# A change to a kernel

A Trainium2 kernel in raw Bass. Each change is traced through the code before it is run; then its result is given, and at the end why.

## The inputs

From the reference program:

~~~python
D_MODEL = 1024
BATCH = 1
SEQ = 512
DEPTH = 1
HEAD_DIM = 128
MIX_WIDTH = D_MODEL
GDN_WIDTH = MIX_WIDTH // 2
RET_WIDTH = MIX_WIDTH - GDN_WIDTH
GDN_HEADS = GDN_WIDTH // HEAD_DIM
RET_HEADS = RET_WIDTH // HEAD_DIM
SHORT_CONV = 4
FFN_CONV = 3
D_FF = ((8 * D_MODEL // 3 + 255) // 256) * 256
CHUNK = 64
RET_ROPE_BASE = 10000.0
EPS = 1e-6
IN_SPLITS = (GDN_WIDTH, GDN_WIDTH, GDN_WIDTH, GDN_WIDTH, GDN_HEADS, GDN_HEADS,
             RET_WIDTH, RET_WIDTH, RET_WIDTH, RET_WIDTH)
IN_COLS = 4 * GDN_WIDTH + 2 * GDN_HEADS + 4 * RET_WIDTH
DEPTH_2 = 2
HEAD_DIM_2 = 64
Q_HEADS = 8
KV_HEADS = 2
GROUP = Q_HEADS // KV_HEADS
ATTN_WIDTH = Q_HEADS * HEAD_DIM_2
KV_WIDTH = KV_HEADS * HEAD_DIM_2
WINDOW = 128
BLOCK = 128
POOL_WIDTH = D_MODEL - ATTN_WIDTH
POOL_WINDOWS = (2, 4, 8, 16)
POOL_GROUPS = len(POOL_WINDOWS)
POOL_GC = POOL_WIDTH // POOL_GROUPS
EVEN_IN = ATTN_WIDTH + 2 * KV_WIDTH + ATTN_WIDTH + POOL_WIDTH + POOL_WIDTH
CONV_WIDTH = D_MODEL
CONV_K = 31
def setup_inputs(seed=0):
    out = dict(first_inputs(seed))
    for name, value in second_inputs(seed + 1).items():
        if name != "x":
            out[name + "_2"] = value
    return out
def setup_inputs(seed=0):
    import zlib
    import numpy as np
    out = dict(_drawn_inputs(seed))
    spreads = {}
    factors = {'gdn_norm_w': 4.504, 'mlp_norm_w': 2.939, 'a_sinks_2': 3.802, 'c_ln_b_2': 4.766}
    for name, (base, spread) in spreads.items():
        noise = np.random.default_rng([zlib.crc32(name.encode()), seed]).standard_normal(out[name].shape)
        drawn = base * np.exp(spread * noise) if base else spread * noise
        out[name] = __import__('jax').numpy.asarray(drawn.astype(out[name].dtype))
    for name, factor in factors.items():
        out[name] = (out[name] * factor).astype(out[name].dtype)
    return out
~~~

## The kernel

This version passes the check below. Parts that the changes do not touch are left out, as marked.

~~~python
import math
from contextlib import ExitStack
import numpy as np
import concourse.bass as bass
from concourse import mybir
P = 128
S = 512
D = 1024
KT = D // P
NB = S // P
H = 4
GW = H * P
# ... lines 13 to 31 left out
MUL, ADD, SUB = ALU.mult, ALU.add, ALU.subtract
# ... lines 33 to 90 left out
def build(nc, a, const, out):
    ctx = ExitStack()
    with ctx:
        base = (nc.sbuf_base + 31) // 32 * 32
        def at(name, shape, dt, off):
            return nc.alloc_sbuf_tensor_at(name, shape, dt, offset=base + off)
        def sem(name):
            return ctx.enter_context(nc.semaphore(name))
        RAW = at("raw", [P, 2, KT, 256], F32, 0)
        WH = at("w_hi", [P, 4, 4, P], F32R, 16384)
        WL = at("w_lo", [P, 4, 4, P], F32R, 24576)
        XA = at("x_a", [P, KT, 2, S], F32R, 32768)
        AR = 65536
        G = 204800
        IDENT = at("ident", [P, P], F32, G)
        ONES = at("ones", [P, P], F32, G + 512)
        RSTD = at("rstd", [P, S], F32, G + 1024)
        ACC = at("acc", [P, S], F32, G + 3072)
        PAR = at("params", [P, NPAR], F32, G + 5120)
        VEC = PAR[:, 0:NVEC]
        GCW = PAR[:, 88:136].rearrange("p (i t) -> p i t", i=4)
        MCW = PAR[:, 136:268].rearrange("p (i t) -> p i t", i=3)
        DCW = PAR[:, 272:520].rearrange("p (i t) -> p i t", i=CK)
        RCOL = at("rstd_col", [P, NB], F32, G + 7200)
        CB = at("const_bias", [P, 4], F32, G + 7232)
        KQ = at("kq", [P, H, 2, S], F32, AR)
        V = at("v", [P, H, S], F32, AR + 16384)
        RV = at("ret_v", [P, H, NB, P], F32, AR + 24576)
        XT = at("x_t", [P, KT, S], F32, AR + 16384)
        GT = at("gates", [P, 8, S], F32, AR + 32768)
        M = at("m", [P, NB * H, P], F32, AR + 32768)
        T = at("t", [P, NB * H, P], F32, AR + 40960)
        TT = at("tt", [P, NB * H, P], F32, AR + 49152)
# ... lines 124 to 130 stand in the diff
        VB = at("vb", [P, H, P], F32, AR + 81920)
        KB = at("kb", [P, H, P], F32, AR + 83968)
        KD = at("kd", [P, H, P], F32, AR + 86016)
        NW = at("nw", [P, H, P], F32, AR + 88064)
        UU = at("uu", [P, H, P], F32, AR + 90112)
        QD = at("qd", [P, H, P], F32, AR + 92160)
        ST8 = at("state", [P, H, P], F32, AR + 94208)
        CS = at("cos_sin", [P, 2, S], F32, AR + 96256)
        DR = at("ret_decay", [P, H, S], F32, AR + 100352)
        RQ = at("rq", [P, 2, S], F32, AR + 108544)
        RK = at("rk", [P, 2, S], F32, AR + 112640)
        RS = at("ret_s", [P, 2, S], F32, AR + 116736)
        SC = at("scratch", [P, 4, S], F32, AR + 124960)
        MASK = at("masks", [P, 3 * P + 6 * 64], F32, AR + 133152)
        AB = at("ab", [16, S], F32, AR + 136224)
        ABR = at("ab_raw", [P, KT, 8], F32, AR + 138272)
        SM = at("small", [P, 12, 16], F32, G + 7264)
        ABW = at("ab_hi_lo", [P, KT, 16], F32R, AR + 116736)
        ABT = SM[:, 0:2, :].rearrange("p a b -> p (a b)").rearrange("p (c e) -> p c e", e=8)
        UPPER = MASK[:, 0:P]
        LOWER = MASK[:, P:2 * P]
        BLOCK = MASK[:, 2 * P:3 * P]
        EYEB = MASK[:, 3 * P:3 * P + BK]
        BLOCK32 = MASK[:, 3 * P + BK:3 * P + BK + 32]
        DQ = at("blocks_cut", [P, NB * H, 32], F32, AR + 73728)
        DH = at("blocks_half", [P, NB * H, 16], F32, AR + 73728 + 2048)
        DB = at("blocks", [P, NB * H, BK], F32, AR + 73728 + 3072)
        XD = at("blocks_inv", [P, NB * H, BK], F32, AR + 73728 + 4096)
        XS = at("row_spread", [P, NB * H, BK], F32, AR + 73728 + 5120)
        XP = at("row_product", [P, NB * H, BK], F32, AR + 73728 + 6144)
        GG = SM[:, 2, :]
# ... lines 162 to 216 left out
        PS = ctx.enter_context(nc.psum_tensor("ps", [P, 8, S], F32))
        MX = PS[:, 4:8, :]
        MEAN = CT[:, 0, :]
        RPOST = PS[:, 6, :]
        YT = (PS[:, 5, :], PS[:, 7, :])
        DSUM = SQ3[:, 0, :]
        SSUM = SQ3[:, 1, :]
        LOGVAR = LSQ[:, 0, :]
        OFFSUM = PS[:, 7, :]
        RLN = PS[:, 6, :]
        raw_in = [sem("raw_in0"), sem("raw_in1")]
        w_hi, w_lo = sem("w_hi_ready"), sem("w_lo_ready")
        half_done = sem("half_done")
        bank_free = sem("bank_free")
        op_src, op_hi, op_lo = sem("op_src"), sem("op_hi"), sem("op_lo")
        sq_ready, acc_done = sem("sq_ready"), sem("acc_done")
        sqw_ready, accw_done = sem("weighted_sq_ready"), sem("weighted_acc_done")
        pre0_mean, pre0_rstd = sem("pre0_mean_ready"), sem("pre0_rstd_ready")
        stat_filled, rstd_ready = sem("stat_filled"), sem("rstd_ready")
        dchain, achain, gchain = sem("dve_step"), sem("act_step"), sem("pool_step")
        x_in = [sem("x_in%d" % k) for k in range(KT)]
        first_in = [sem("first_weights_in0"), sem("first_weights_in1")]
        par_in, taps_in = sem("norm_weights_in"), sem("conv_taps_in")
        dr_in, out_done = sem("ret_decay_in"), sem("out_done")
        c2_in, x2_in, ali_in = sem("const2_in"), sem("x2_in"), sem("alibi_in")
        ident_in = sem("ident_in")
        head_in, head_hi, head_lo = sem("head_weights_in"), sem("head_hi_ready"), sem("head_lo_ready")
        ones_ready = sem("ones_ready")
        conv_ready, silu_done = sem("gdn_conv_ready"), sem("gdn_silu_done")
# ... lines 246 to 252 stand in the diff
        dmm_ready, dexp, dt_ready = sem("dmm_ready"), sem("decay_exp"), sem("dt_ready")
        g_filled, m_ready, qk_filled = sem("g_filled"), sem("m_ready"), sem("qk_filled")
        qkt_ready, t2_ready = sem("qkt_ready"), sem("t2_ready")
        blocks_cut = sem("blocks_cut")
        tt_filled, tt_ready = sem("tt_filled"), sem("tt_ready")
        xp_filled, xs_ready = sem("xp_filled"), sem("xs_ready")
        txp_filled, upd_done = sem("txp_filled"), sem("upd_done")
        t_filled, t_taken = sem("t_filled"), sem("t_taken")
        rot_ready = sem("ret_rotated")
        rs_filled, rs_ready = sem("ret_s_filled"), sem("ret_s_ready")
        ro_filled, ro_ready = sem("ret_o_filled"), sem("ret_o_ready")
        rsq_ready, rssq_filled, rr_ready = sem("ret_sq"), sem("ret_ssq_filled"), sem("ret_rstd")
        tok_filled, tokv_ready, tokk_ready = sem("tok_filled"), sem("tok_v_ready"), sem("tok_k_ready")
        nw_filled, nw_ready = sem("nw_filled"), sem("nw_ready")
        u_filled, u_ready = sem("u_filled"), sem("u_ready")
        qd_ready = sem("qd_ready")
        so_filled, o_ready, s_ready = sem("so_filled"), sem("gdn_o_ready"), sem("state_ready")
        gate_done, head_gated = sem("gate_silu"), sem("head_gated")
        ff_conv, ff_silu = sem("ff_conv"), sem("ff_silu")
        sc_filled, sc_ready, p_exp, p_ready = (sem("scores_filled"), sem("scores_max"),
                                               sem("probs_exp"), sem("probs_ready"))
        pt_filled, pt_ready = sem("pt_filled"), sem("pt_ready")
        ov_filled, ov_taken = sem("att_o_filled"), sem("att_o_taken")
        pool_ready, py_filled, py_taken = sem("pooled_ready"), sem("pool_y_filled"), sem("pool_y_taken")
        ff_prod, ff_hi, ff_lo = sem("ff_product"), sem("ff_hi"), sem("ff_lo")
        sig_done = sem("sigmoid_done")
        tap_rounded, tap_parts = sem("tap_hi_ready"), sem("tap_parts_ready")
        tapw_ready, glu_ready = sem("tap_weights_ready"), sem("glu_ready")
        g_hi, g_lo = sem("glu_hi_ready"), sem("glu_lo_ready")
# ... lines 282 to 293 left out
        def f32(ap):
            return ap.bitcast(F32)
# ... lines 296 to 299 left out
        def _(sp):
# ... lines 301 to 331 left out
            sp.dma_start(ALD[:, 0:4], a["gdn_a_log"][0].rearrange("(a n) -> a n", a=1)
                         .broadcast_to([P, 4])).then_inc(c2_in, 16)
            sp.dma_start(ALD[:, 4:8], a["gdn_dt_bias"][0].rearrange("(a n) -> a n", a=1)
                         .broadcast_to([P, 4])).then_inc(c2_in, 16)
# ... lines 336 to 370 left out
            for p in range(U5 // 2, U6 // 2):
# ... lines 372 to 381 left out
                if j == 1:
# ... lines 383 to 387 left out
                    sp.dma_start(SINK[:, :], a["a_sinks_2"][0].rearrange("(a n) -> a n", a=1)
                                 .broadcast_to([P, QH])).then_inc(ali_in, 16)
# ... lines 390 to 399 left out
            for p in range(U7 // 2, U7 // 2 + 8):
# ... lines 401 to 406 left out
                if j == 2:
                    sp.wait_ge(op_src, 32)
                    sp.dma_start(WPOST[:, :], a["post_norm_2"][1:2, :].broadcast_to([P, D])) \
# ... lines 410 to 446 left out
        def _(gp):
            def split_lo(n, later=0):
                gp.wait_ge(w_hi, later + n + 1)
                nc.gpsimd.tensor_tensor(ring_half(WL, n), raw_half(n), f32(ring_half(WH, n)), SUB) \
# ... lines 451 to 454 left out
            nc.gpsimd.memset(ONES[:, :], 1.0).then_inc(ones_ready, 1)
# ... lines 456 to 458 left out
            for k, hi, lo in ((0, head_hi, head_lo), (2, w_hi, w_lo)):
                for n in range(2):
                    gp.wait_ge(hi, n + 1)
                    nc.gpsimd.tensor_tensor(WL[:, n, k:k + 2, :], RAW[:, 0, k:k + 2, n * P:(n + 1) * P],
                                            f32(WH[:, n, k:k + 2, :]), SUB).then_inc(lo, 1)
# ... lines 464 to 467 left out
            nc.gpsimd.tensor_tensor(LB[:, :, :], LOWER.unsqueeze(1).broadcast_to([P, 16, P]),
                                    BETA.unsqueeze(2).broadcast_to([P, 16, P]), MUL).then_inc(lb_ready, 1)
# ... lines 470 to 479 left out
            def tap_parts_made():
# ... lines 481 to 491 left out
                nc.gpsimd.tensor_tensor(DCWL[:, 1:32, :], DCW[:, :, :], f32(DCWH[:, 1:32, :]), SUB) \
                    .then_inc(tap_parts, 1)
                gp.wait_ge(tap_parts, 9)
            def tap_weights(k, parts=(0, 1)):
# ... lines 496 to 502 left out
                for part in parts:
                    taps = (DCWH, DCWL)[part]
                    w = TW0[:, part, :, :] if k == 0 else TW[:, k % 4, part, :, :]
                    nc.gpsimd.tensor_tensor(w.rearrange("p j (q c) -> p (j q) c", c=32),
                                            EYE32[:, :].unsqueeze(1).broadcast_to([P, 32, 32]),
                                            f32(taps[:, :, k]).unsqueeze(2).broadcast_to([P, 32, 32]), MUL) \
# ... lines 509 to 520 left out
        def _(act):
# ... lines 522 to 526 left out
            def step(ins):
                steps[0] += 1
                ins.then_inc(achain, 1)
                act.wait_ge(achain, steps[0])
            def split_hi(n, i=None):
# ... lines 532 to 536 left out
                elif i is None:
# ... lines 538 to 542 left out
                nc.scalar.activation(ring_half(WH, n), raw_half(n), ACT.Copy).then_inc(w_hi, 1)
# ... lines 544 to 552 left out
            def operand_hi(src, dst, scale):
                nc.scalar.activation(dst, src, ACT.Copy, scale=scale).then_inc(op_hi, 1)
            def square(st, k, src, dst):
                if k >= 2:
                    act.wait_ge(acc_done, squares_before(st) + k - 1)
                nc.scalar.activation(dst, src, ACT.Square).then_inc(sq_ready, 1)
# ... lines 559 to 580 left out
            for n in range(2):
                nc.scalar.activation(WH[:, n, 0:2, :], RAW[:, 0, 0:2, n * P:(n + 1) * P], ACT.Copy) \
# ... lines 583 to 586 left out
            for n in range(2):
                nc.scalar.activation(WH[:, n, 2:4, :], RAW[:, 0, 2:4, n * P:(n + 1) * P], ACT.Copy) \
# ... lines 589 to 606 left out
            def tile_silu(u):
                act.wait_ge(conv_ready, u + 1)
                d = KQ[:, u % 4, u // 4, :] if u < 8 else V[:, u - 8, :]
                nc.scalar.activation(d, d, ACT.Silu).then_inc(silu_done, 1)
            def values(c):
                act.wait_ge(tok_filled, 2 * c + 2)
                for h in range(H):
                    nc.scalar.activation(VB[:, h, :], PS[:, 5, h * P:(h + 1) * P], ACT.Copy,
                                         scale=BETA[:, 4 * c + h:4 * c + h + 1]).then_inc(tokv_ready, 1)
            def new_values(c):
                act.wait_ge(u_filled, c + 1)
                nc.scalar.activation(UU[:, :, :], PS[:, 7, :].rearrange("p (h v) -> p h v", h=H), ACT.Copy) \
                    .then_inc(u_ready, 1)
            def outputs(c):
                act.wait_ge(so_filled, 2 * c + 1)
                nc.scalar.activation(KQ[:, :, 1, c * P:(c + 1) * P],
                                     PS[:, 6, :].rearrange("p (h i) -> p h i", h=H), ACT.Copy) \
                    .then_inc(o_ready, 1)
            def weights_t(c):
                act.wait_ge(nw_filled, c)
                nc.scalar.activation(NW[:, :, :], PS[:, 6, :].rearrange("p (h c) -> p h c", h=H), ACT.Copy) \
                    .then_inc(nw_ready, 1)
            def inverse_columns(l):
                s = 1 << l
                for c in range(NB):
                    act.wait_ge(t_filled, 4 * (l - FIRST_LEVEL - 1) + c + 1)
                    t_, ps = (x.rearrange("p h (b two s) -> p h b two s", two=2, s=s)[:, :, :, 0, :]
                              for x in (T[:, 4 * c:4 * c + 4, :],
                                        PS[:, 4 + c, :].rearrange("p (h i) -> p h i", h=H)))
                    nc.scalar.activation(t_, ps, ACT.Copy).then_inc(t_taken, 1)
            def ret_out(h):
                act.wait_ge(ro_filled, h + 1)
                nc.scalar.activation(RV[:, h, :, :].rearrange("p b i -> p (b i)"), PS[:, 6, :], ACT.Copy) \
                    .then_inc(ro_ready, 1)
            def ret_norm(r):
                table(LN_EXP_SET)
                act.wait_ge(rssq_filled, r + 1)
                rr = RR[:, 2 * r:2 * r + 2, :]
                step(nc.scalar.activation(rr, MX[:, 0:2, :], ACT.Ln, bias=CB[:, 0:1], scale=1.0 / P))
                nc.scalar.activation(rr, rr, ACT.Exp, scale=-0.5).then_inc(rr_ready, 1)
            def ret_operand(h):
                act.wait_ge(op_src, h + 1)
                operand_hi(RV[:, h, :, :].rearrange("p b i -> p (b i)"), XA[:, h, 0, :], 1.0)
            for u in range(U1, U2):
                if u == 15:
                    split_hi(34)
                else:
# ... lines 654 to 662 stand in the diff
                    act.wait_ge(sp_in, 1)
                    step(nc.scalar.activation(SPM, SPM, ACT.Exp))
                    step(nc.scalar.activation(SPM, SPM, ACT.Ln, bias=CB[:, 2:3]))
                    step(nc.scalar.activation(ALD[:, 0:4], ALD[:, 0:4], ACT.Exp))
                    nc.scalar.activation(SPB, SPB, ACT.Exp, scale=-1.0).then_inc(sp_done, 1)
# ... lines 668 to 674 stand in the diff
                    step(nc.scalar.activation(R4[:, :, :], MX, ACT.Ln, bias=CB[:, 0:1]))
                    nc.scalar.activation(R4[:, :, :], R4[:, :, :], ACT.Exp, scale=-0.5, bias=CB[:, 1:2]) \
                        .then_inc(r4_ready, 1)
                if u == 14:
                    act.wait_ge(gc_ready, 1)
                    nc.scalar.activation(EGC, GC, ACT.Exp).then_inc(eb_ready, 1)
                    act.wait_ge(gcb_filled, 1)
                    nc.scalar.activation(EB[:, :, :].rearrange("p a i -> p (a i)"),
                                         MX.rearrange("p b s -> p (b s)"), ACT.Exp).then_inc(eb_ready, 1)
                    split_hi(33)
                    act.wait_ge(dmm_ready, 1)
                    nc.scalar.activation(T[:, :, :], T[:, :, :], ACT.Exp).then_inc(dexp, 1)
                    act.wait_ge(dmm_ready, 2)
                    nc.scalar.activation(M[:, :, :], M[:, :, :], ACT.Exp, scale=-1.0).then_inc(dexp, 1)
                if u == 16:
                    act.wait_ge(c2_in, 80)
                    act.wait_ge(m_ready, 1)
                    for r in range(0, P, 32):
                        nc.scalar.activation(DQ[r:r + 32, :, :], M[r:r + 32, :, r:r + 32], ACT.Copy) \
                            .then_inc(blocks_cut, 1)
                    nc.scalar.activation(XD[:, :, :], EYEB.unsqueeze(1).broadcast_to([P, 16, BK]), ACT.Copy) \
                        .then_inc(blocks_cut, 1)
                if u in LEVEL_AT and u > T_AT:
                    inverse_columns(LEVEL_AT[u])
                if u in RET_GAP:
                    ret_out(RET_GAP.index(u))
                if u == T_AT - 1:
                    act.wait_ge(tt_filled, 1)
                    nc.scalar.activation(TT[:, :, :].rearrange("p a i -> p (a i)"),
                                         MX.rearrange("p b s -> p (b s)"), ACT.Copy).then_inc(tt_ready, 1)
                if u == 24:
                    values(0)
                if u == 25:
                    act.wait_ge(ro_ready, 4)
                    nc.scalar.activation(RR[:, :, :], RV[:, :, :, :].rearrange("p h b i -> p h (b i)"),
                                         ACT.Square).then_inc(rsq_ready, 1)
# ... lines 711 to 730 left out
                if u == 31:
# ... lines 732 to 741 left out
                    for h in range(H):
                        nc.scalar.activation(RR[:, h, :], KQ[:, h, 1, :], ACT.Square).then_inc(rsq_ready, 1)
# ... lines 744 to 752 left out
            def head_operand(h):
                act.wait_ge(op_src, 4 + h + 1)
                operand_hi(KQ[:, h, 1, :], XA[:, 4 + h, 0, :], 1.0)
# ... lines 756 to 780 left out
            def gate_and_product(j, n):
# ... lines 782 to 784 left out
                else:
                    act.wait_ge(ff_prod, n + (j - 1))
                    nc.scalar.activation(ACTS[:, bass.ds(n + (j - 2), 1), 0, :]
                                         .rearrange("p a s -> p (a s)"), PRODF[:, j - 2, :], ACT.Copy) \
# ... lines 789 to 802 left out
            def from_down(k):
# ... lines 804 to 808 left out
                nc.scalar.activation(SQW[:, k % 2, :], RES[:, k, :], ACT.Square, scale=vec("final_norm_w", k)) \
# ... lines 810 to 840 left out
            for u in range(U5, U6):
# ... lines 842 to 850 left out
                if j == 0:
                    act.wait_ge(vt_filled, 1)
                    nc.scalar.activation(VS[:, :, :], PS[:, 7, :].rearrange("p (b d) -> p b d", b=NB),
                                         ACT.Copy).then_inc(vt_ready, 1)
                if 2 <= j <= 9:
                    act.wait_ge(pt_filled, j - 1)
                    lo = 1 if j - 2 < 2 else 0
                    nc.scalar.activation(PTS[:, :, lo:2, :],
                                         PS[:, 6:8, :].rearrange("p b (t w i) -> p (b t) w i", t=2, w=2)
                                         [:, :, lo:2, :], ACT.Copy).then_inc(pt_ready, 1)
                if 1 <= j <= 8:
                    probs(j - 1)
                if 2 <= j <= 9:
                    b, tp = (j - 2) // 2, (j - 2) % 2
                    act.wait_ge(ov_filled, j - 1)
                    nc.scalar.activation(MIXF[:, 2 * tp:2 * tp + 2, b * P:(b + 1) * P],
                                         PS[:, 6, 0:256].rearrange("p (t i) -> p t i", t=2),
                                         ACT.Copy).then_inc(ov_taken, 1)
                if j >= 0:
                    split_second(u)
                if j == 9:
                    act.wait_ge(py_filled, 1)
                    for g in range(4):
                        nc.scalar.activation(PL[:, g, :], MX[:, g, :], ACT.Copy,
# ... lines 875 to 894 left out
            for u in range(U6, U7):
                splits(u)
                k = u - U6
                if k == 1:
                    nc.scalar.activation(DCWH[:, 1:32, :], DCW[:, :, :], ACT.Copy).then_inc(tap_rounded, 1)
# ... lines 900 to 908 left out
            for k in range(KT):
# ... lines 910 to 916 left out
                nc.scalar.activation(SQ5[:, k, :], RES[:, k, :], ACT.Square).then_inc(sq_ready, 1)
            def gated(k):
# ... lines 919 to 925 left out
                nc.scalar.activation(GH[:, k % 2, HEAD:], GLU[:, k % 2, :], ACT.Copy).then_inc(g_hi, 1)
# ... lines 927 to 929 left out
            def last_phase(k):
                act.wait_ge(cv_filled, k + 1)
                for r in range(4):
                    nc.scalar.activation(CV[32 * r:32 * r + 32, k, :], PS[96:128, 4 + r, :], ACT.Copy) \
                        .then_inc(cv_copied, 1)
            def ln_square(k):
# ... lines 936 to 938 left out
                nc.scalar.activation(LSQ[:, k % 2, :], CV[:, k, :], ACT.Square).then_inc(lsq_ready, 1)
# ... lines 940 to 978 left out
            def x_by_token(k):
                act.wait_ge(rest_filled, k + 1)
                nc.scalar.activation(REST[:, :, k * P:(k + 1) * P],
                                     PS[:, REST_BANK[k], :].rearrange("p (b f) -> p b f", b=NB),
                                     ACT.Copy).then_inc(rest_taken, 1)
# ... lines 984 to 992 left out
            def square_by_token(g, b):
# ... lines 994 to 999 left out
                nc.scalar.activation(CT[:, b % 2, :], PS[:, (M8 + b) % 4, :], ACT.Square,
# ... lines 1001 to 1021 left out
        def _(dve):
# ... lines 1023 to 1025 left out
            def step(ins):
                steps[0] += 1
                ins.then_inc(dchain, 1)
                dve.wait_ge(dchain, steps[0] if late[0] is None else late[0] + steps[0])
            def tile_done(u):
                dve.wait_ge(half_done, halves_when_done(u))
            def operand_lo(f, src, dst_lo, dst_hi, scale=1.0):
                dve.wait_ge(op_hi, f + 1)
                v.scalar_tensor_tensor(out=dst_lo, in0=src, scalar=scale, in1=f32(dst_hi), op0=MUL, op1=SUB) \
# ... lines 1035 to 1044 left out
            def lastdim(ap):
                return ap.unsqueeze(2).broadcast_to([P, 16, P])
# ... lines 1047 to 1063 left out
            def conv_tile(u):
                t = {0: 4, 1: 0, 2: 8}[u // 4] + u % 4
                d = KQ[:, u % 4, u // 4, :] if u < 8 else V[:, u - 8, :]
# ... lines 1067 to 1093 left out
            def level(l):
# ... lines 1095 to 1104 left out
                mask = MASK[0:i1, 3 * P + 64 * l:3 * P + 64 * (l + 1)].rearrange("p (b s) -> p b s", s=s) \
                    .unsqueeze(1).broadcast_to([i1, H, 64 // s, s])
# ... lines 1107 to 1109 left out
                for c in range(NB):
                    dve.wait_ge(txp_filled, n + c + 1)
                    u_ = half(TT[0:i1, 4 * c:4 * c + 4, :], 1)
                    v.tensor_tensor(u_, u_, part(4 + c, 256), SUB).then_inc(upd_done, 1)
            def level_by_halves(l):
                s = 2 << l
                n = 4 * (l - FIRST_LEVEL)
                mask = MASK[:, 3 * P + 64 * l:3 * P + 64 * l + 32].unsqueeze(1).broadcast_to([P, H, 32])
# ... lines 1118 to 1121 left out
                for c in range(NB):
                    dve.wait_ge(txp_filled, n + c + 1)
                    for r in (slice(0, 64), slice(64, P)):
                        u_ = TT[r, 4 * c:4 * c + 4, r].rearrange("p h (b two s) -> p h b two s", two=2, s=s) \
                            [:, :, :, 1, :]
                        ins = v.tensor_tensor(u_, u_, PS[r, 4 + c, 256:256 + P]
                                              .rearrange("p (h b s) -> p h b s", h=H, s=s), SUB)
                    ins.then_inc(upd_done, 1)
            def by_block(ap):
                return ap.rearrange("p (b c) -> p b c", c=BK).unsqueeze(1).broadcast_to([P, 16, P // BK, BK])
            def cut_blocks():
                dve.wait_ge(blocks_cut, 4)
                step(v.tensor_tensor(DQ[:, :, :], DQ[:, :, :], BLOCK32.unsqueeze(1).broadcast_to([P, 16, 32]), MUL))
# ... lines 1135 to 1137 left out
                step(v.tensor_tensor(XD[:, :, 0:1], XD[:, :, 0:1], DB[:, :, 0:1], SUB))
            def eliminate(k):
# ... lines 1140 to 1143 left out
                step(v.tensor_tensor(XP[:, :, 0:w], XS[:, :, 0:w],
                                     DB[:, :, k:k + 1].broadcast_to([P, 16, w]), MUL))
                step(v.tensor_tensor(XD[:, :, 0:w], XD[:, :, 0:w], XP[:, :, 0:w], SUB))
# ... lines 1147 to 1154 left out
            def keys(c):
                kt = PS[:, 4, :].rearrange("p (h d) -> p h d", h=H)
                dve.wait_ge(tok_filled, 2 * c + 1)
                if c > 0:
                    step(v.tensor_tensor(KB[:, :, :], kt, BEN[:, 4 * c:4 * c + 4].unsqueeze(2)
                                         .broadcast_to([P, H, P]), MUL))
                    state(c - 1)
                v.tensor_tensor(KD[:, :, :], kt, KDC[:, 4 * c:4 * c + 4].unsqueeze(2)
                                .broadcast_to([P, H, P]), MUL).then_inc(tokk_ready, 1)
                if c > 0:
                    v.tensor_tensor(QD[:, :, :], KQ[:, :, 1, c * P:(c + 1) * P],
                                    EB[:, 4 * c:4 * c + 4, :], MUL).then_inc(qd_ready, 1)
            def state(c):
                dve.wait_ge(so_filled, 2 * c + 2)
                for h in range(H):
                    ps = PS[:, 7, h * P:(h + 1) * P]
                    if c == 0:
                        ins = v.tensor_copy(ST8[:, h, :], ps)
                    else:
                        ins = v.scalar_tensor_tensor(out=ST8[:, h, :], in0=ST8[:, h, :],
                                                     scalar=EB[:, 4 * c + h, P - 1:P], in1=ps,
                                                     op0=MUL, op1=ADD)
                ins.then_inc(s_ready, 1)
            for u in range(U1, U2):
                if u == 4:
                    dve.wait_ge(ab_filled, 1)
                    v.tensor_tensor(AB[:, :], PS[0:16, 7, :], RSTD[0:16, :], MUL).then_inc(ab_rows, 1)
                if u == 8:
                    dve.wait_ge(abt_filled, 1)
                    abt = PS[:, 7, 0:64].rearrange("p (c two e) -> p c two e", two=2, e=8)
                    step(v.tensor_copy(ABT, abt[:, :, 0, :]))
                    step(v.tensor_tensor(ABT, ABT, abt[:, :, 1, :], ADD))
                    v.tensor_copy(RCOL[:, :], PS[:, 6, 0:NB]).then_inc(rcol_ready, 1)
                    spm, spr, spb = (x.rearrange("p (c h) -> p c h", h=H) for x in (SPM, SPR, SPB))
                    step(v.tensor_tensor(spr, ABT[:, :, 0:4],
                                         ALD[:, 4:8].unsqueeze(1).broadcast_to([P, NB, H]), ADD))
# ... lines 1191 to 1196 stand in the diff
                    spr = SPR.rearrange("p (c h) -> p c h", h=H)
                    step(v.tensor_tensor(SPR, SPR, SPM, ADD))
                    step(v.scalar_tensor_tensor(out=gg, in0=spr, scalar=-1.0,
                                                in1=ALD[:, 0:4].unsqueeze(1).broadcast_to([P, NB, H]),
# ... lines 1201 to 1208 stand in the diff
                    dve.wait_ge(gc_filled, 1)
                    v.tensor_copy(GC, PS[:, 4, 0:16]).then_inc(gc_ready, 1)
                    v.tensor_tensor(CS[:, 0, :], CS[:, 0, :], RSTD[:, :], MUL)
                    step(v.tensor_tensor(CS[:, 1, :], CS[:, 1, :], RSTD[:, :], MUL))
                    dve.wait_ge(r4_ready, 2)
                    v.tensor_tensor(KQ[:, :, 1, :], KQ[:, :, 1, :], R4[:, :, :], MUL).then_inc(kq_normed, 1)
                if u == 14:
                    dve.wait_ge(eb_ready, 1)
                    step(v.scalar_tensor_tensor(out=BEN, in0=BETA, scalar=-1.0, in1=EGC, op0=MUL, op1=MUL))
                    dve.wait_ge(eb_ready, 2)
                    v.tensor_tensor(TT[:, :, :], MX16, lastdim(GC), SUB).then_inc(x1_ready, 1)
                    dve.wait_ge(x1_ready, 1)
                    v.tensor_scalar(T[:, :, :], TT[:, :, :], 0.0, None, ALU.min).then_inc(dmm_ready, 1)
                    v.tensor_scalar(M[:, :, :], TT[:, :, :], 0.0, None, ALU.max).then_inc(dmm_ready, 1)
                if u == 16:
                    dve.wait_ge(m_ready, 1)
                    tile_done(16)
                    rotate_first(16)
                    cut_blocks()
                    for k in range(1, BK - 1):
                        eliminate(k)
                    v.tensor_tensor(T[:, :, :], T[:, :, :], UPPER.unsqueeze(1).broadcast_to([P, 16, P]), MUL) \
                        .then_inc(dt_ready, 1)
                    dve.wait_ge(dt_ready, 1)
                    v.tensor_copy(KDC.unsqueeze(2), T[:, :, P - 1:P])
                    dve.wait_ge(qk_filled, 1)
                    v.tensor_tensor(QKT[:, :, :], MX16, T[:, :, :], MUL).then_inc(qkt_ready, 1)
                    dve.wait_ge(qkt_ready, 1)
                    v.tensor_tensor(T[:, :, :].rearrange("p a (b c) -> p a b c", c=BK),
                                    XD[:, :, :].unsqueeze(2).broadcast_to([P, 16, P // BK, BK]),
# ... lines 1239 to 1275 left out
                if u == 1:
# ... lines 1277 to 1279 left out
                    v.tensor_tensor(ABW[:, :, 8:16], ABR[:, :, :], f32(ABW[:, :, 0:8]), SUB).then_inc(ab_split, 1)
# ... lines 1281 to 1289 left out
            for h in range(H):
                dve.wait_ge(rsq_ready, 1 + h + 1)
                o = KQ[:, h, 1, :]
                v.scalar_tensor_tensor(out=o, in0=o, scalar=vec("gdn_norm_w"), in1=GT[:, 4 + h, :],
                                       op0=MUL, op1=MUL).then_inc(head_gated, 1)
            for h in range(H + 1):
                if h < H:
                    dve.wait_ge(rr_ready, 2 + h + 1)
                    dve.wait_ge(head_gated, h + 1)
                    o = KQ[:, h, 1, :]
                    v.tensor_tensor(o, o, RR[:, h, :], MUL).then_inc(op_src, 1)
                if h >= 1:
                    operand_lo(12 + h - 1, KQ[:, h - 1, 1, :], XA[:, 3 + h, 1, :], XA[:, 3 + h, 0, :])
# ... lines 1303 to 1318 left out
            with dve.Fori(0, 11) as i:
# ... lines 1320 to 1339 left out
                for j in range(2):
# ... lines 1341 to 1343 left out
                    v.tensor_tensor(act_lo, PRODF[:, j, :], f32(act_hi), SUB).then_inc(ff_lo, 1)
# ... lines 1345 to 1369 left out
            def scores(j):
# ... lines 1371 to 1380 left out
                step(v.tensor_tensor(AS[:, 3, 0:4], sink, AS[:, 0, 0:4], SUB))
                v.tensor_scalar(AS[:, 1, 0:4], AS[:, 0, 0:4], -1.0, None, MUL).then_inc(sc_ready, 1)
            def normalize(j):
# ... lines 1384 to 1388 left out
                v.tensor_tensor(sb, sb, AS[:, 4, 0:4].unsqueeze(2).broadcast_to([P, 4, 256 - lo]), MUL) \
                    .then_inc(p_ready, 1)
            def pool(g):
# ... lines 1392 to 1397 left out
                step(v.scalar_tensor_tensor(out=PL[:, g, :], in0=src[:, 16:], scalar=0.5 ** (g + 1),
                                            in1=UPD[:, 0, 16:], op0=MUL, op1=SUB))
                step(v.tensor_tensor(src[:, 16:32], src[:, 16:32], ITAB[:, g, :], MUL))
                v.tensor_tensor(PL[:, g, 0:16], src[:, 16:32], UPD[:, 0, 16:32], SUB).then_inc(pool_ready, 1)
# ... lines 1402 to 1476 left out
            def glu(k):
# ... lines 1478 to 1489 left out
                v.tensor_tensor(GL[:, k % 2, HEAD:], GLU[:, k % 2, :], f32(GH[:, k % 2, HEAD:]), SUB) \
# ... lines 1491 to 1507 left out
            def center(k):
                dve.wait_ge(dchain, steps[0])
                dve.wait_ge(cv_ready, k + 1)
                v.scalar_tensor_tensor(out=CV[:, k, :], in0=CV[:, k, :], scalar=vec("dw_b", k), in1=MEAN,
                                       op0=ADD, op1=SUB).then_inc(centered, 1)
# ... lines 1513 to 1524 left out
            def ln_statistics():
# ... lines 1526 to 1529 left out
                step(v.scalar_tensor_tensor(out=ACC[:, :], in0=PS[:, 6, :], scalar=1.0 / D, in1=ACC[:, :],
                                            op0=MUL, op1=SUB))
# ... lines 1532 to 1623 left out
        def _(pe):
# ... lines 1625 to 1632 left out
            def half_unit(n, out, X, k0, kn, first, last, fill=None, later=None, midst=None):
                for s_ in (w_hi, w_lo):
                    pe.wait_ge(s_, n + 1 if later is None else later + (n + 1))
                for k in range(kn):
                    if k == 2 and midst is not None:
                        midst()
                    if fill is not None:
# ... lines 1640 to 1644 left out
            def deltanet_ssq():
# ... lines 1646 to 1648 left out
                for h in range(H):
                    pe.wait_ge(rsq_ready, 1 + h + 1)
                    mm(PS[:, 4 + h, :], ONES[:, :], RR[:, h, :], start=True, stop=True).then_inc(rssq_filled, 1)
# ... lines 1652 to 1671 left out
            def two_units(q, m, X, k0, j0, fill=None, midway=None):
                for k in range(4):
                    if k == 0 and midway is not None:
                        stat(midway)
                    if fill is not None:
# ... lines 1677 to 1691 left out
            def unit(u, m, X, fill=None, later=None, mlater=None, midway=None, between=None, third=None):
# ... lines 1693 to 1722 left out
                if m >= 4:
                    pe.wait_ge(bank_free, m - 3 if mlater is None else mlater + (m - 3))
                out = PS[:, m % 4, :]
                half_unit(2 * u, out, X, 0, 4, True, False, fill, later)
                if between is not None:
                    between()
                half_unit(2 * u + 1, out, X, 4, 4, False, True, fill, later, third)
            def wide_half(n, X, fill=None, last_of=None):
# ... lines 1731 to 1735 left out
                if fill is not None:
                    operand(8 * fill + k)
                w, wl = (r[:, n % 4, :, :].rearrange("p t c -> p (t c)") for r in (WH, WL))
                for b in range(NB):
# ... lines 1740 to 1743 left out
                    if k == KT - 1 and b < NB - 1 and last_of is not None:
# ... lines 1745 to 1760 left out
            def stat(st):
                pe.wait_ge(acc_done, squares_before(st) + 8)
                mm(PS[:, 7, :], ONES[:, :], ACC[:, :], start=True, stop=True).then_inc(stat_filled, 1)
            def attention_stat():
                pe.wait_ge(acc_done, squares_before(4) + 7)
                mm(PS[:, 7, :], ONES[:, :], ACC[:, :], start=True, stop=False)
                pe.wait_ge(sq_ready, squares_before(5))
                mm(PS[:, 7, :], ONES[:, :], SQ3[:, 1, :], start=False, stop=True).then_inc(stat_filled, 1)
            def pre1_stat():
                pe.wait_ge(sq_ready, squares_before(5) + 8)
                mm(PS[:, 7, :], ONES[:, :], SQ5[:, KT - 2, :], start=True, stop=False)
                mm(PS[:, 7, :], ONES[:, :], SQ5[:, KT - 1, :], start=False, stop=False)
                pe.wait_ge(acc5_ready, 1)
                mm(PS[:, 7, :], ONES[:, :], ACC[:, :], start=False, stop=True).then_inc(stat_filled, 1)
            def final_stats():
                stat(2)
                pe.wait_ge(accw_done, KT)
                mm(PS[:, 6, :], ONES[:, :], ACCW[:, :], start=True, stop=True).then_inc(stat_filled, 1)
            def rstd_columns(n):
                pe.wait_ge(rstd_ready, n)
                for b in range(NB):
                    ins = mm(PS[:, 6, b:b + 1], RSTD[0:1, b * P:(b + 1) * P], ONES[0:1, 0:1],
# ... lines 1783 to 1785 left out
            for _ in range(16):
                mm(PS[:, 7, 0:P], ONES[:, :], ONES[:, :], start=True, stop=True)
# ... lines 1788 to 1815 left out
            def t_transposes():
# ... lines 1817 to 1822 left out
                for a_ in range(16):
                    ins = tr(PS[:, 4 + a_ // 4, (a_ % 4) * P:(a_ % 4 + 1) * P], T[:, a_, :], IDENT[:, :])
                ins.then_inc(tt_filled, 1)
            def level(l):
# ... lines 1827 to 1853 left out
                for c in range(NB):
                    pe.wait_ge(xs_ready, n + c + 1)
                    for h in range(H):
                        a_ = 4 * c + h
                        if l == 5:
                            ins = mm(PS[0:64, 4 + c, 256 + h * 64:256 + (h + 1) * 64], T[0:64, a_, 0:64],
                                     half(XZ[0:64, c, h, :], 1), start=True, stop=True)
                        else:
                            for r in halves:
                                ins = mm(PS[r, 4 + c, 256 + h * 32:256 + (h + 1) * 32], T[r, a_, r],
                                         XZ[r, c, h, 0:32], start=True, stop=True)
                    ins.then_inc(txp_filled, 1)
            def by_token(c):
# ... lines 1867 to 1869 left out
                for j, bank in ((0, 4), (1, 5)):
                    for h in range(H):
                        src = KQ[:, h, 0, c * P:(c + 1) * P] if j == 0 else V[:, h, c * P:(c + 1) * P]
# ... lines 1873 to 1910 left out
            def ret_ssq(r):
# ... lines 1912 to 1914 left out
                for h in range(2):
                    ins = mm(PS[:, 4 + h, :], ONES[:, :], RR[:, 2 * r + h, :], start=True, stop=True)
                ins.then_inc(rssq_filled, 1)
            for u in range(U1, U2):
                if 12 <= u < 16:
                    wide_half(2 * u, XA)
                    wide_half(2 * u + 1, XA)
                elif u == T_AT:
                    unit(u, u, XA, between=t_transposes)
                elif u == 26:
                    unit(u, u, XA, between=lambda: new_values(0))
                elif u == 31:
                    unit(u, u, XA, between=lambda: weights_t(3), third=lambda: new_values(3))
                else:
                    unit(u, u, XA, fill=0 if u == 0 else None, midway=0)
                if u == 5:
                    pe.wait_ge(ab_split, 2)
                    pe.wait_ge(rstd_ready, 1)
                    for k in range(KT):
                        if k > 0:
                            mm(PS[0:8, 7, :], ABW[:, k, 0:8], XA[:, k, 1, :], start=False, stop=False)
                        ins = mm(PS[0:16, 7, :], ABW[:, k, :], XA[:, k, 0, :], start=k == 0, stop=k == KT - 1)
                        if k == 0:
                            mm(PS[0:8, 7, :], ABW[:, k, 0:8], XA[:, k, 1, :], start=False, stop=False)
                    ins.then_inc(ab_filled, 1)
                if u == 7:
                    pe.wait_ge(ab_rows, 1)
                    pe.wait_ge(ident_in, 16)
                    rstd_columns(1)
                    for c in range(NB):
                        ins = tr(PS[:, 7, 16 * c:16 * c + 16], AB[:, c * P:(c + 1) * P], IDENT[0:16, 0:16])
# ... lines 1946 to 1968 stand in the diff
                        pe.wait_ge(x1_ready, 1)
                        pe.wait_ge(kq_normed, 2)
                    else:
                        pe.wait_ge(m_ready, 1)
                    for c in range(NB):
                        for h in range(H):
                            ins = mm(PS[:, 4 + c, h * P:(h + 1) * P], KQ[:, h, 0, c * P:(c + 1) * P],
                                     KQ[:, h, u - 15, c * P:(c + 1) * P], start=True, stop=True)
                    ins.then_inc(g_filled if u == 15 else qk_filled, 1)
                if u in LEVEL_AT:
                    heads = sum(g < u for g in RET_GAP)
                    if heads:
                        pe.wait_ge(ro_ready, heads)
                        pe.wait_ge(rs_ready, 4 * heads)
                    level(LEVEL_AT[u])
                if u in RET_GAP:
                    pe.wait_ge(qkt_ready, 1)
                    ret_head(RET_GAP.index(u))
                if u == 24:
                    pe.wait_ge(rs_ready, 16)
                    pe.wait_ge(upd_done, 16)
                    by_token(0)
                if u == 25:
                    ret_ssq(0)
                if u == 26:
                    pe.wait_ge(rr_ready, 1)
                    by_token(1)
                    out_and_state(0)
                if u == 27:
# ... lines 1998 to 2099 left out
            for _ in range(22):
                mm(PS[:, 4, 0:P], ONES[:, :], ONES[:, :], start=True, stop=True)
            def conv_part(k):
# ... lines 2103 to 2109 left out
                for j in range(TAP_STEPS):
                    for part, g in ((0, GH), (0, GL), (1, GH)):
                        for r in range(4):
                            p = slice(32 * r, 32 * r + 32)
                            first, last = j == 0 and part == 0 and g is GH, j == TAP_STEPS - 1 and part == 1
# ... lines 2115 to 2118 left out
            def shift_mean():
                pe.wait_ge(bank_free, M7 + SHIFT_AFTER + 1 - 3)
                pe.wait_ge(shift_sum, 1)
                mm(PS[:, (M7 + SHIFT_AFTER + 1) % 4, :], ONES[:, :], ACC[:, :], start=True, stop=True) \
                    .then_inc(shift_filled, 1)
            def ln_sums():
                pe.wait_ge(cv_ready, KT)
                pe.wait_ge(dsum_ready, 1)
                mm(PS[:, 7, :], ONES[:, :], DSUM, start=True, stop=True).then_inc(lnsum_filled, 1)
                pe.wait_ge(lsq_added, KT - 1)
                mm(PS[:, 6, :], ONES[:, :], SSUM, start=True, stop=True).then_inc(lnsum_filled, 1)
# ... lines 2130 to 2158 left out
def constants():
# ... lines 2160 to 2181 left out
    return {
# ... lines 2183 to 2187 left out
        "inv_cnt": np.broadcast_to((1.0 / cnt).astype(f)[None], (P, 4, 16)).copy(),
# ... lines 2189 to 2191 left out
def by_partition(x):
    return x.reshape(-1, P).T
def laid_out(inputs):
    x = {name: np.ascontiguousarray(inputs[name]) for name in _AS_GIVEN}
    x["a_sinks_2"] = np.ascontiguousarray(x["a_sinks_2"][:, SCORE_ORDER])
    x["x"] = np.ascontiguousarray(inputs["x"][0].T.reshape(KT, P, S).transpose(1, 0, 2))
# ... lines 2198 to 2225 left out
~~~

## The check

Each version is built for the chip and then run in the instruction-level simulator with its race detector on. The run must end, and the outputs must be finite and agree with the reference within bounds. A version can fail by a data race, a semaphore race, a deadlock, NaN or inf, wrong values, a read of memory that it has not written, or a refusal by the build. The simulator fills memory that was never written with NaN and refuses most reads of bytes that still belong to an earlier tile. The race detector takes semaphore waits and drains, with what follows from them, as order. Queue order serves between TensorE's matmuls and transposes, except in the row-tile case below; on another engine it does not order a compute instruction's write after an earlier compute instruction's read, whatever the distance. It also counts as data races, when nothing orders them, two engines on one PSUM bank and 32-partition quadrant, reads included; two matmuls from different row tiles of one tiling mode into one bank and quadrant; and two Pool instructions in which different Q7 cores both read or both write the same 16 partitions, the cores being counted from each operand's start partition. A wait on an engine's compute instruction covers its earlier compute instructions. Most reads of SBUF or PSUM bytes last written under another tensor's name are refused, padding included.

## Change 1, to the kernel above

~~~diff
--- before.py
+++ after.py
@@ -124,7 +124,15 @@
         QKT = at("qkt", [P, NB * H, P], F32, AR + 57344)
         R4 = at("r4", [P, H, S], F32, AR + 57344)
         EB = at("eb", [P, NB * H, P], F32, AR + 65536)
-        SQ4 = at("sq4", [P, H, S], F32, AR + 65536)
+        KSQ = at("key_squares", [P, H, S], F32, AR + 65536)
+        QSQ = at("query_squares", [P, H, S], F32, AR + 49152)
+        SQH = (at("key_squares_hi", [P, H, S], F32R, AR + 32768), at("query_squares_hi", [P, H, S], F32R, AR + 124960))
+        SQL = (at("key_squares_lo", [P, H, S], F32R, AR + 108544), at("query_squares_lo", [P, H, S], F32R, AR + 65536))
+        GUH = at("decay_upper_hi", [P, NB * H, P], F32R, AR + 40960)
+        GUL = at("decay_upper_lo", [P, NB * H, P], F32R, AR + 49152)
+        GGH = at("decay_hi", [P, 16], F32R, AR + 136224)
+        GGL = at("decay_lo", [P, 16], F32, AR + 136224 + 64)
+        ONESR = at("ones_r", [P, P], F32R, G + 512)
         XZ = at("xz", [P, NB, H, P], F32, AR + 73728)
         LB = at("lb", [P, NB * H, P], F32, AR + 73728)
         RR = at("rr", [P, H, S], F32, AR + 73728)
@@ -246,7 +254,8 @@
         ab_split, ab_filled, ab_rows = sem("ab_split"), sem("ab_filled"), sem("ab_rows")
         abt_filled, abt_ready, rcol_ready = sem("abt_filled"), sem("abt_ready"), sem("rcol_ready")
         sp_in, sp_done, gb_ready = sem("softplus_in"), sem("softplus_exp"), sem("g_beta_ready")
-        sqk, ssq_filled, r4_ready = sem("kq_squares"), sem("kq_ssq_filled"), sem("kq_norm_ready")
+        sqk, ssq_filled, r4_ready = sem("kq_squares_hi"), sem("kq_ssq_filled"), sem("kq_norm_ready")
+        sqk_lo = sem("kq_squares_lo")
         kq_normed, gu_ready = sem("kq_normed"), sem("gu_ready")
         gc_filled, gc_ready, lb_ready = sem("gc_filled"), sem("gc_ready"), sem("lb_ready")
         gcb_filled, eb_ready, x1_ready = sem("gcb_filled"), sem("eb_ready"), sem("x1_ready")
@@ -654,9 +663,14 @@
                     splits(u)
                 for i in SILU_AT.get(u, ()):
                     tile_silu(i)
-                if u == 6:
-                    act.wait_ge(silu_done, 4)
-                    nc.scalar.activation(SQ4[:, :, :], KQ[:, :, 0, :], ACT.Square).then_inc(sqk, 1)
+                if u == 6 or u == 10:
+                    act.wait_ge(silu_done, u - 2)
+                    q = (u - 6) // 4
+                    nc.scalar.activation((KSQ, QSQ)[q][:, :, :], KQ[:, :, q, :], ACT.Square).then_inc(sqk, 1)
+                if u == 7 or u == 11:
+                    q = (u - 7) // 4
+                    act.wait_ge(sqk, 2 * q + 1)
+                    nc.scalar.activation(SQH[q][:, :, :], (KSQ, QSQ)[q][:, :, :], ACT.Copy).then_inc(sqk, 1)
                 if u == 12:
                     act.wait_ge(silu_done, 8)
                     table(LN_EXP_SET)
@@ -668,7 +682,6 @@
                     act.wait_ge(ssq_filled, 1)
                     step(nc.scalar.activation(R4[:, :, :], MX, ACT.Ln, bias=CB[:, 0:1]))
                     nc.scalar.activation(R4[:, :, :], R4[:, :, :], ACT.Exp, scale=-0.5).then_inc(r4_ready, 1)
-                    nc.scalar.activation(SQ4[:, :, :], KQ[:, :, 1, :], ACT.Square).then_inc(sqk, 1)
                 if u == 13:
                     act.wait_ge(ssq_filled, 2)
                     act.wait_ge(kq_normed, 1)
@@ -1191,6 +1204,11 @@
                     step(v.scalar_tensor_tensor(out=SPM, in0=SPR, scalar=-1.0, in1=SPR, op0=MUL, op1=ALU.min))
                     step(v.tensor_scalar(SPR, SPR, 0.0, None, ALU.max))
                     v.tensor_copy(spb, ABT[:, :, 4:8]).then_inc(sp_in, 1)
+                if u == 9 or u == 12:
+                    q = (u - 9) // 3
+                    dve.wait_ge(sqk, 2 * q + 2)
+                    v.tensor_tensor(SQL[q][:, :, :], (KSQ, QSQ)[q][:, :, :], f32(SQH[q][:, :, :]), SUB) \
+                        .then_inc(sqk_lo, 1)
                 if u == 12:
                     dve.wait_ge(sp_done, 1)
                     gg = GG.rearrange("p (c h) -> p c h", h=H)
@@ -1201,8 +1219,12 @@
                                                 op0=MUL, op1=MUL))
                     step(v.tensor_scalar(SPB, SPB, 1.0, None, ADD))
                     v.reciprocal(BETA, SPB).then_inc(gb_ready, 1)
-                    v.tensor_tensor(T[:, :, :], UPPER.unsqueeze(1).broadcast_to([P, 16, P]), lastdim(GG), MUL) \
-                        .then_inc(gu_ready, 1)
+                    step(v.tensor_copy(GGH[:, :], GG))
+                    step(v.tensor_tensor(GGL[:, :], GG, f32(GGH[:, :]), SUB))
+                    dve.wait_ge(sqk_lo, 2)
+                    for gu, g in ((GUH, f32(GGH[:, :])), (GUL, GGL[:, :])):
+                        v.tensor_tensor(gu[:, :, :], UPPER.unsqueeze(1).broadcast_to([P, 16, P]), lastdim(g), MUL) \
+                            .then_inc(gu_ready, 1)
                     dve.wait_ge(r4_ready, 1)
                     v.tensor_tensor(KQ[:, :, 0, :], KQ[:, :, 0, :], R4[:, :, :], MUL).then_inc(kq_normed, 1)
                 if u == 13:
@@ -1946,23 +1968,27 @@
                     ins.then_inc(abt_filled, 1)
                 if u == 12 or u == 13:
                     pe.wait_ge(conv_ready, 12)
-                    pe.wait_ge(sqk, u - 11)
+                    pe.wait_ge(sqk, 2 * (u - 11))
+                    pe.wait_ge(sqk_lo, u - 11)
                     pe.wait_ge(sp_in, 1)
                     pe.wait_ge(rcol_ready, 1)
                     if u == 13:
                         pe.wait_ge(r4_ready, 1)
-                        pe.wait_ge(gu_ready, 1)
+                        pe.wait_ge(gu_ready, 2)
                         mm(PS[:, 4, 0:16], UPPER, GG, start=True, stop=True).then_inc(gc_filled, 1)
                     for h in (1, 2, 3, 0):
                         if h == 0 and u == 13:
                             pe.wait_ge(gc_ready, 1)
-                        ins = mm(PS[:, 4 + h, :], ONES[:, :], SQ4[:, h, :], start=True, stop=True)
+                        mm(PS[:, 4 + h, :], ONESR[:, :], SQH[u - 12][:, h, :], start=True, stop=False)
+                        ins = mm(PS[:, 4 + h, :], ONESR[:, :], SQL[u - 12][:, h, :], start=False, stop=True)
                     ins.then_inc(ssq_filled, 1)
                 if u == 14:
                     pe.wait_ge(r4_ready, 2)
                     for c in range(NB):
-                        ins = mm(PS[:, 4 + c, :], ONES[:, :],
-                                 T[:, 4 * c:4 * c + 4, :].rearrange("p h i -> p (h i)"), start=True, stop=True)
+                        for gu in (GUH, GUL):
+                            ins = mm(PS[:, 4 + c, :], ONESR[:, :],
+                                     gu[:, 4 * c:4 * c + 4, :].rearrange("p h i -> p (h i)"),
+                                     start=gu is GUH, stop=gu is GUL)
                     ins.then_inc(gcb_filled, 1)
                 if u == 15 or u == 16:
                     if u == 15:
~~~

### Trace

1. The diff, hunk by hunk.
 - Tensors: SQ4 becomes KSQ (AR+65536) and QSQ (AR+49152). SQH is added at AR+32768 and AR+124960, SQL at AR+108544 and AR+65536. GUH is at AR+40960, GUL at AR+49152, GGH and GGL at AR+136224 and 64 bytes on, ONESR at G+512.
 - Semaphores: `sqk` is kept under a new label and `sqk_lo` is added.
 - ScalarE: squares at u 6 and 10, high parts at 7 and 11. The query square at u 12 is removed.
 - VectorE: low parts at u 9 and 12. At u 12 GG is split and GUH/GUL are built, with two gu_ready increments.
 - TensorE: new waits. Sums of squares and the decay broadcast become pairs of F32R matmuls into banks 4 to 7.

2. `sqk` counts. ScalarE increments at u 6, 7, 10 and 11, giving 1, 2, 3, 4. The u 7 copy waits for 1 and the u 11 copy for 3. VectorE waits for 2 at u 9 and for 4 at u 12. TensorE waits for 2 at u 12 and 4 at u 13. All increments come from one engine in sequence, and the copies wait on the squares, so each value has one meaning provided the square at 10 follows the copy at 7. ScalarE is strict FIFO, so completions come in that order.

3. `sqk_lo` reaches 1 at u 9 and 2 at u 12. TensorE waits `u - 11`, that is 1 and 2. `gu_ready` now gets two increments, and TensorE waits for 2 at u 13, before u 14 reads GUH and GUL. These agree.

4. Could the new waits form a cycle? At VectorE u 12 the low part needs sqk 4, from ScalarE u 11. That ScalarE step needs silu_done 8 at u 10, hence conv tiles up to the eighth; the SILU_AT table is left out, but the old u 12 block already waited silu_done 8. TensorE u 12 needs sqk 2 and sqk_lo 1, both from earlier units. VectorE `r4_ready` 1 needs ssq_filled 1, from TensorE u 12, which needs sqk_lo 1 only. No cycle appears in the printed lines.

5. Space reuse at AR+65536. KSQ spans 65536 to 73728 and is read by ScalarE (the copy that raises sqk to 2) and by VectorE at u 9. SQL[1] is written there by VectorE at u 12, after sqk 4, which covers ScalarE's read. VectorE's own earlier read needs a wait between. TensorE's wait on sqk_lo does not come back to it by then; the conv and `step` calls between u 9 and 12 would, such as those behind `conv_ready`, but the body of `conv_tile` that makes them is left out. That one stays undecided on the printed lines.

6. EB on the same bytes. ScalarE writes EB at u 14 after `act.wait_ge(gcb_filled, 1)`. TensorE raises gcb_filled after its u 13 reads of SQL[1], so the wait covers them.

7. AR+49152: QSQ is 4 × 512 × 4 = 8192 bytes, to 57344, clear of R4 at 57344. ScalarE's read of QSQ is behind sqk 4. VectorE's read is closed by `dve.wait_ge(sqk_lo, 2)` before GUL is written. At u 14 TT overwrites GUL after eb_ready 2, which follows gcb_filled. T over GUH is later still.

8. AR+32768: SQH[0] ends at 40960, where GUH starts. M is written over it at u 14, long after ssq_filled. SQL[0] ends at 116736, exactly where ABW starts. SQH[1] lies exactly over SC. Whether a conv tile for V still uses SC when ScalarE is at u 11 rests on left-out lines; ScalarE's copy waits only for `sqk` 3. No verdict is drawn from that.

9. GGH and GGL lie on AB's bytes. AB is last read by the transposes behind abt_filled, and VectorE waited abt_filled at u 8. GGH is written by the stepped copy and GGL by the stepped subtraction before either is read. GGH is F32R and read through `f32(...)`, the same tensor's name.

10. Legality. KSQ, QSQ, the low parts and GUL are SBUF operands from partition 0, so no quadrant mismatch arises. Each new matmul has 512 output columns, one bank. The first of each pair has `start=True` and the second `start=False`, and no other group opens in that bank between them. GC in bank 4 is guarded by `pe.wait_ge(gc_ready, 1)` before h = 0.

11. Writers of each F32R matmul operand, by name. SQH: ScalarE copies. SQL: VectorE subtractions. GUH and GUL: the u 12 products. ONESR: declared `at("ones_r", [P, P], F32R, G + 512)`, the bytes of `at("ones", [P, P], F32, G + 512)`. Who writes it? The only printed write of those bytes is `nc.gpsimd.memset(ONES[:, :], 1.0)`, under the name "ones". The name ones_r is new in this diff, so left-out lines, unchanged, cannot write it, and no hunk writes it.

12. Follow that to first use. At u 12 TensorE passes sqk 2 and sqk_lo 1 and issues `mm(PS[:, 4 + h, :], ONESR[:, :], SQH[u - 12][:, h, :], start=True, stop=False)` with h = 1. The stationary operand reads 512 bytes per partition from G+512, all last written as "ones". This is not a bitcast view of ONES like `f32(ap)`, but a second allocation. The check refuses most reads of bytes last written under another tensor's name. The value 1.0 would be exact in either format, so the numbers would be good, but the read is refused before they matter.

13. Weighing. The unwritten ones_r is met on every schedule at the first new matmul of u 12. The SC overlap and the same-engine reuse in step 5 are only possible, on lines not shown. A builder objection to an F32R operand whose bytes come from an F32 memset is conceivable; the Trainium skill does not say. Values would be close, given the high and low parts. The forecast is a refused read of memory not written under its name.

Verdict before the run: it reads memory that it has not written, or goes out of bounds (chance of passing: 8 in 100).

### Result

The version read memory that it had not written, or went out of bounds.

~~~text
RuntimeError: Attempt to read data for sbuf tensor ones_r_81 (id: 38) accessed memory that's potentially conflicting with
  - ones_54 (line 96, 
~~~

## Trying a fix

Steps 11 and 12 found it: `ones_r_81` (id 38) is `ONESR`, and `ones_54` is `ONES` on the same bytes. Line 96 is the `alloc_sbuf_tensor_at` call; the message is cut there. `ONESR` needs its own bytes and a write; dead `AB` bytes serve.

~~~diff
--- before.py
+++ after.py
@@ -133,5 +133,5 @@
         GGH = at("decay_hi", [P, 16], F32R, AR + 136224)
         GGL = at("decay_lo", [P, 16], F32, AR + 136224 + 64)
-        ONESR = at("ones_r", [P, P], F32R, G + 512)
+        ONESR = at("ones_r", [P, P], F32R, AR + 136224 + 128)
         XZ = at("xz", [P, NB, H, P], F32, AR + 73728)
         LB = at("lb", [P, NB * H, P], F32, AR + 73728)
@@ -1198,4 +1198,5 @@
                     step(v.tensor_copy(ABT, abt[:, :, 0, :]))
                     step(v.tensor_tensor(ABT, ABT, abt[:, :, 1, :], ADD))
+                    v.tensor_copy(ONESR[:, :], ONES[:, :])
                     v.tensor_copy(RCOL[:, :], PS[:, 6, 0:NB]).then_inc(rcol_ready, 1)
                     spm, spr, spb = (x.rearrange("p (c h) -> p c h", h=H) for x in (SPM, SPR, SPB))
~~~

The copy gives `ONESR` an F32R writer after `abt_filled`, and TensorE's `rcol_ready` wait covers it. Its 512 bytes run from 128 to 640 of the 2048 that `AB` held, past `GGL`. A left-out tensor might share them before u 14. The larger risk is hidden: `SQH[1]` on `SC` while the last conv tiles run, and the reuse of `KSQ`. Passing is somewhat more likely than not. Chance of passing: 66 in 100.

The patched version passed the check.

The run confirms that `ONESR`, with its own bytes and a writer, can be read at u 12 and u 14; it was not run on a chip. The patch satisfies the name rule and keeps every part of the change, at the price of one VectorE copy and 512 bytes per partition. The matmuls get the same 1.0 as in the failing version, so the patch only quiets the check; it changes no value. That no left-out tensor shares those bytes before u 14 was a guess; the run met no conflict. A bitcast view of `ONES` would be another place to mend, untested.

## Why change 1 failed

The rule is the check's own: most reads of SBUF or PSUM bytes last written under another tensor's name are refused. Before the change these matmuls read `ONES[:, :]`, the name that `nc.gpsimd.memset(ONES[:, :], 1.0)` wrote.

The bytes at `G + 512` hold 1.0 whichever name reads them, a value that needs no rounding, and names do not exist on a chip, so only the checker objects. Not run on a chip.

The trace in hindsight. The forecast before the first run was right, and steps 11 and 12 decided it.

Step 5 (VectorE's read of `KSQ` before `SQL[1]` overwrites it) and step 8 (`SQH[1]` exactly over `SC`, 124960 to 133152) rested on left-out lines. The patched version keeps both overlaps and ran with the race detector on, so in the simulator neither is a fault. Step 13's doubt about a build refusal of an F32R operand filled by an F32 memset is settled too: the build let the failing version through to the simulator.

To carry over. When a change declares a second tensor over an existing tensor's bytes, for another dtype or any other use, see that the last write of those bytes before each read is under the name that is read; for most reads, correct values under another name do not satisfy this check.
